# A change to a kernel

A Trainium2 kernel in raw Bass. Each change is traced through the code before it is run; then its result is given, and at the end why.

## The inputs

From the reference program:

~~~python
D_MODEL = 1024
BATCH = 1
SEQ = 512
DEPTH = 2
GRID_W = 64
CTX_LEN = 256
D_MIX = D_MODEL
F_GROUPS = 4
F_GROUP_DIM = 64
F_WIDTH = F_GROUPS * F_GROUP_DIM
MLA_HEADS = 8
QK_NOPE_DIM = 64
QK_ROPE_DIM = 32
V_HEAD_DIM = 64
MLA_WIDTH = MLA_HEADS * V_HEAD_DIM
Q_LORA_RANK = 256
KV_LORA_RANK = 128
CONV_WIDTH = D_MIX - F_WIDTH - MLA_WIDTH
CONV_KERNEL = 31
D_IN = F_WIDTH + Q_LORA_RANK + KV_LORA_RANK + QK_ROPE_DIM + 2 * CONV_WIDTH
SPLITS = (F_WIDTH,
          F_WIDTH + Q_LORA_RANK,
          F_WIDTH + Q_LORA_RANK + KV_LORA_RANK,
          F_WIDTH + Q_LORA_RANK + KV_LORA_RANK + QK_ROPE_DIM)
D_FF = 4 * D_MODEL
N_MOD = 6
ROPE_BASE = 10000.0
ROPE_AXIS_DIM = QK_ROPE_DIM // 2
ATTN_SCALE = (QK_NOPE_DIM + QK_ROPE_DIM) ** -0.5
Q_BLOCK = 128
EPS = 1e-6
HEAD_DIM = 64
ROPE_THETA = 10000.0
DIFF_HEADS = 4
DIFF_QK_DIM = HEAD_DIM
DIFF_V_DIM = 2 * HEAD_DIM
GQA_Q_HEADS = 8
GQA_KV_HEADS = 2
GQA_GROUP = GQA_Q_HEADS // GQA_KV_HEADS
SGU_DIM = D_MODEL
CONV_W = 3
def setup_inputs(seed=0):
    out = dict(first_inputs(seed))
    for name, value in second_inputs(seed + 1).items():
        if name != "x":
            out[name + "_2"] = value
    return out
def setup_inputs(seed=0):
    import zlib
    import numpy as np
    out = dict(_drawn_inputs(seed))
    spreads = {}
    factors = {'ctx': 4.949,
     'norm1_g': 4.986,
     'q_norm_g': 8.0,
     'kv_norm_g': 8.0,
     'b_dw': 8.0,
     'conv_ln_g': 6.729,
     'conv_ln_b': 8.0,
     'diff_lq1_2': 2.945,
     'diff_lk1_2': 2.75,
     'diff_lq2_2': 3.609,
     'diff_lk2_2': 3.099,
     'diff_subln_2': 4.478,
     'gqa_q_norm_2': 8.0,
     'gqa_k_norm_2': 8.0,
     'sgu_b_s_2': 2.717,
     'ffn_conv_b_2': 7.018,
     'sgu_v_norm_2': 3.3}
    for name, (base, spread) in spreads.items():
        noise = np.random.default_rng([zlib.crc32(name.encode()), seed]).standard_normal(out[name].shape)
        drawn = base * np.exp(spread * noise) if base else spread * noise
        out[name] = __import__('jax').numpy.asarray(drawn.astype(out[name].dtype))
    for name, factor in factors.items():
        out[name] = (out[name] * factor).astype(out[name].dtype)
    return out
~~~

## The kernel

This version passes the check below. Parts that the changes do not touch are left out, as marked.

~~~python
from contextlib import ExitStack
import numpy as np
import concourse.bass as bass
from concourse import mybir
F32 = mybir.dt.float32
F32R = mybir.dt.float32r
ACT = mybir.ActivationFunctionType
ALU = mybir.AluOpType
AX = mybir.AxisListType
P = 128
D = 1024
KD = D // P
NC_, NX = 256, 512
T = NC_ + NX
CTX, LAT, ALL = (0, NC_), (NC_, T), (0, T)
EPS = 1e-6
GRID_W = 64
CH = 6 * KD
TAPS = 31
# ... lines 20 to 24 left out
HD = 64
GQA_SCALE = HD ** -0.5
QUARTERS, QK = 4, 8
# ... lines 28 to 37 left out
VEC, _at = {}, 0
for _name, _size in VEC_SIZES:
    VEC[_name] = _at
# ... lines 41 to 43 left out
MLP_STEPS = 16
# ... lines 45 to 48 left out
N_BLOCK2 = 2 * N_IN[1]
# ... lines 50 to 58 left out
N_NORMED = 5
# ... lines 60 to 64 left out
MOD_TURN, MOD_DOWN = 4, 4
PAIR_LAG = 3
def two_towers(nc, a):
    ctx = ExitStack()
    with ctx:
# ... lines 70 to 72 left out
        def at(name, cols, dt=F32, offset=None):
# ... lines 74 to 86 left out
        small_w, _ = at("small_w", 4096)
        vec, _ = at("vectors", NVEC)
# ... lines 89 to 91 left out
        coef, _ = at("coefficients", 64)
        ident, _ = at("identity", P)
        ones, _ = at("ones", P)
# ... lines 95 to 97 left out
        rstd, _ = at("rstd", T)
# ... lines 99 to 101 left out
        tiny, _ = at("tiny", 64)
# ... lines 103 to 111 left out
        tmp2 = tmp[:, :].rearrange("p (s t) -> p s t", s=2)
# ... lines 113 to 129 left out
        v1 = region(5496, 6, 512)
# ... lines 131 to 136 left out
        ab = l_f[:, 1536:1536 + 3072].rearrange("p (k n) -> p k n", k=6)
# ... lines 138 to 159 left out
        def bank(b, r0=0, r1=P, c0=0, c1=512):
            return psum[r0:r1, b, c0:c1]
        def V(name, i=0, n=1):
            return vec[:, VEC[name] + i:VEC[name] + i + n]
        def M(block, chunk, k, which):
            return mod3[:, block * CH + chunk * KD + k, which:which + 1]
# ... lines 166 to 176 left out
        gained_sum, r_final = small_w[:, 1024:1536], small_w[:, 1536:2048]
        gained = small_w[:, 0:1024].rearrange("p (s t) -> p s t", s=2)
        ctx_sum = rstd[:, 0:NC_]
# ... lines 180 to 183 left out
        def sem(name):
            return ctx.enter_context(nc.semaphore(name))
# ... lines 186 to 190 left out
        m_first = [sem(f"first_modulation_landed{k}") for k in range(KD)]
# ... lines 192 to 198 left out
        drained = [sem("drained_even"), sem("drained_odd")]
# ... lines 200 to 204 left out
        const_ready = sem("const_ready")
        sq_ready = sem("norm_squares")
# ... lines 207 to 213 stand in the diff
        scaled = sem("norm_scaled")
        norm_hi = sem("norm_hi")
# ... lines 216 to 222 left out
        class Chain:
            def __init__(self, eng, s):
                self.eng, self.s, self.n, self.plus = eng, s, 0, 0
            def mark(self, ins):
                ins.then_inc(self.s, 1)
                self.n += 1
                return self.n
            def wait(self, n=None):
                self.eng.wait_ge(self.s, (self.n if n is None else n) + self.plus)
# ... lines 232 to 239 left out
        s2 = {n: sem("b2_" + n) for n in ["sq", "sum", "normed", "perm", "roped",
                                          "sub_sq", "sub_sum", "sub_ln", "sub_r", "mixed", "mix_t", "mix_hi",
                                          "mix_lo", "sv_sq", "sv_sum", "ws_r", "gated", "g_ready", "prod", "f_hi", "f_lo", "sv",
                                          "lam"]}
# ... lines 244 to 257 left out
        def pair_plan():
            pairs, groups = [], []
            turns = pvs = 0
            def group(tile, q0, kind, looks):
# ... lines 262 to 265 left out
                for j in range(2):
                    for n, (qt, kt) in enumerate(looks):
                        post = "plain" if len(looks) == 1 else ("first", "second")[n]
                        rows = [slice(64 * side, 64 * side + 64) for side in range(2)]
                        pairs.append(dict(
                            group=gr, half=j, post=post, last=j == 1 and n == len(looks) - 1,
# ... lines 272 to 293 left out
        def projections(layer):
# ... lines 295 to 299 left out
            per = len(plans[layer]) // HEADS
# ... lines 301 to 312 left out
            roped = [min(n for n, (h, g) in enumerate(seq) if h == x and g[0] == ("q", LAT)) + 1
                     for x in range(HEADS)]
            return seq, before, behind, ready, roped
# ... lines 316 to 322 stand in the diff
                    if 0 <= d - LN_FROM[layer] - 2 * g < 3]
        flat = psum[:, :, :].rearrange("p b c -> p (b c)")
# ... lines 325 to 349 left out
        def _(sp):
# ... lines 351 to 396 left out
            m0 = MOD_GROUP
            for layer in (0, 1):
# ... lines 399 to 418 left out
                n1 = n0 + IN_TILES + OUT_TILES
                per = MOD_QUARTER[layer]
# ... lines 421 to 433 left out
            for part, kk in enumerate(FFN_PARTS):
# ... lines 435 to 438 left out
                n, m0 = n + 2 * kk, m0 + kk // 2 * MOD_TURN
# ... lines 440 to 452 left out
        def _(pool):
# ... lines 454 to 470 left out
            def tap(layer, k):
                x0 = NC_ + PAD if layer else 0
                parts = [(x0, CW)] if layer else [(0, CW // 2), (CW // 2, CW)]
                for a0, a1 in parts:
                    src = u_pad[:, 1, a0 + k:a1 + k]
                    wt = V("dw", (2 * layer + 1) * TAPS + k)
                    dst = conv[:, 1, a0:a1]
                    if k == 0:
                        pooled.mark(nc.gpsimd.tensor_scalar(dst, src, wt, V("bdw", 2 * layer + 1),
                                                            ALU.mult, ALU.add))
                        continue
                    pooled.wait()
                    prod = tap_scratch[:, 0:a1 - a0]
                    pooled.mark(nc.gpsimd.tensor_scalar(prod, src, wt, None, ALU.mult))
                    pooled.wait()
                    last = nc.gpsimd.tensor_tensor(dst, dst, prod, ALU.add)
                    if k == TAPS - 1 and a1 == CW:
                        last.then_inc(tapped, 1)
                    else:
                        pooled.mark(last)
# ... lines 491 to 503 left out
        def _(act):
# ... lines 505 to 512 left out
            def ahead(n, shift=0):
                if n + 2 < N_TILES:
                    split(n + 2, shift)
            def inv_sqrt(dst, src, n, rows=P):
                chain.mark(nc.scalar.activation(dst, src, ACT.Ln, bias=tiny[0:rows, 0:1], scale=1.0 / n))
                chain.wait()
                return nc.scalar.activation(dst, dst, ACT.Exp, scale=-0.5)
            def square(v, k, cols):
                if k >= 3:
                    act.wait_ge(sq_added, 5 * sq(v) + k - 2)
                dst = rstd[:, cols[0]:cols[1]] if k == 0 else tmp2[:, k % 2, cols[0]:cols[1]]
                nc.scalar.activation(dst, res3[:, k, cols[0]:cols[1]], ACT.Square).then_inc(sq_ready, 1)
            def squares(v, cols, t, m):
                act.wait_ge(drained[t % 2], t // 2 + 1)
                square(v, m, cols)
            def square_ctx(k):
                if k >= 3:
                    act.wait_ge(sq_ctx_added, k - 2)
                nc.scalar.activation(tmp2[:, k % 2, 0:NC_] if k else ctx_sum, res3[:, k, 0:NC_],
                                     ACT.Square).then_inc(sq_ctx, 1)
            def square_gained(k):
# ... lines 534 to 540 stand in the diff
                                                scale=1.0 / D))
                chain.wait()
                x = rstd[:, cols[0]:cols[1]]
# ... lines 544 to 558 stand in the diff
                for (s0, s1), b in segs:
                    last = nc.scalar.activation(dst(s0, s1), bank(2 * (t % 2) + b, c1=s1 - s0), func)
                last.then_inc(drained[t % 2], 1)
# ... lines 562 to 568 stand in the diff
                square(0, k, ALL)
            split(0)
# ... lines 571 to 573 left out
            for layer in (0, 1):
# ... lines 575 to 622 left out
                def proj_ev(n):
                    h, group = seq[n]
                    act.wait_ge(sa["proj"], n + 1)
                    for i, (kind, (x, y)) in enumerate(group):
                        c = place_of(group, i)
                        r = 96 if kind == "q" else 64
                        dst = (qbuf if kind == "q" else kbuf)[0:r, h % 2, x:y]
                        if (kind, (x, y)) == ("q", LAT):
                            if h:
                                act.wait_ge(sa["proj_dve"], h)
                            nc.scalar.activation(rtmp[96:128, :], bank(7, 96, 128), ACT.Copy,
                                                 scale=-MLA_SCALE)
# ... lines 635 to 642 stand in the diff
                        last = nc.scalar.activation(zf[:, c, seg[0]:seg[1]],
                                                    bank(2 + c if b else 4 + c, c1=w(seg)), ACT.Copy)
# ... lines 645 to 691 left out
                def conv_silu():
                    segs = [LAT, CTX] if layer == 0 else [LAT]
                    act.wait_ge(s["ln"], 5 * len(segs))
                    for seg in segs:
                        for c in range(2):
                            last = nc.scalar.activation(conv_of(c, seg), conv_of(c, seg), ACT.Silu,
                                                        bias=V("lnb", 2 * layer + c))
# ... lines 699 to 728 left out
                n1, t1 = n0 + IN_TILES + OUT_TILES, t0 + IN_TILES + OUT_TILES
# ... lines 730 to 733 left out
                def quarter(i, last_one=False):
                    for j in range(MLP_STEPS):
# ... lines 736 to 741 left out
                        if j < 8:
                            t = t1 + j
                            act.wait_ge(tile_done, i * MLP_STEPS + (n1 + j + 1))
# ... lines 745 to 750 left out
                            act.wait_ge(drained[t % 2], i * 8 + (t // 2 + 1))
                            nc.scalar.activation(hid_hi3[:, j, c0:c1], tmp2[:, j % 2, c0:c1], ACT.Copy)\
                              .then_inc(hid_hi, 1)
                            if last_one and layer:
# ... lines 755 to 786 stand in the diff
                name, idx = QK_ORDER[j]
                if name == "q":
                    nc.scalar.activation(q2[:, idx, :], bank(2 * ((t2 + j) % 2) + 1), ACT.Identity,
                                         scale=1.0 if j < N_NORMED else -GQA_SCALE)\
                      .then_inc(drained[(t2 + j) % 2], 1)
                else:
                    copy_out(t2 + j, lambda x, y: k2[:, idx, x:y], ALL)
                if 1 <= j <= N_NORMED:
# ... lines 795 to 798 left out
                    inv_sqrt(inverse(sg), sums(sg), HD).then_inc(s2["sub_r"], 1)
                if j < N_NORMED:
                    seg = LAT if name == "q" else ALL
                    act.wait_ge(drained[(t2 + j) % 2], (t2 + j) // 2 + 1)
# ... lines 803 to 808 stand in the diff
                act.wait_ge(tile_done, n0 + j + 1)
                if c in (0, 2):
# ... lines 811 to 820 left out
                nc.scalar.activation(dst, src, ACT.Copy).then_inc(drained[t % 2], 1)
            act.wait_ge(s2["lam"], 2)
            nc.scalar.activation(coef[:, 0:2], bank(7, c1=2), ACT.Exp).then_inc(s2["lam"], 1)
            sa = att[2]
            def pair_exp(d):
                for side in range(2):
# ... lines 827 to 834 left out
                    nc.scalar.activation(p_slot(i % 4).rearrange("p (b c) -> p b c", b=2),
                                         psum[:, 2 * side:2 * side + 2, 0:384], ACT.Exp,
                                         bias=tiny[:, 4 + i % 4:5 + i % 4], scale=-1.0,
# ... lines 838 to 859 left out
            for d in range(n_pairs + 2):
# ... lines 861 to 865 left out
                if d in SUB_AT:
# ... lines 867 to 870 left out
                    nc.scalar.activation(rstd[:, 0:NX], bank(7), ACT.Ln, bias=tiny[:, 0:1],
                                         scale=1.0 / P).then_inc(s2["sub_ln"], 1)
# ... lines 873 to 996 left out
        def _(pe):
# ... lines 998 to 1049 left out
            def norm(v, cols):
                pe.wait_ge(sq_added, 5 * sq(v) + 5)
                for (s0, s1), dst in sum_banks(cols):
                    pe.matmul(dst, ones[:, :], rstd[:, s0:s1], start=True, stop=False)
                for k in (6, 7):
                    pe.wait_ge(sq_ready, 8 * sq(v) + k + 1)
                    for (s0, s1), dst in sum_banks(cols):
                        mm = pe.matmul(dst, ones[:, :], tmp2[:, k % 2, s0:s1], start=False, stop=k == 7)
                mm.then_inc(sum_ready, 1)
# ... lines 1059 to 1077 left out
            for layer in (0, 1):
# ... lines 1079 to 1266 left out
                n1, t1 = n0 + IN_TILES + OUT_TILES, t0 + IN_TILES + OUT_TILES
# ... lines 1268 to 1270 left out
                def quarter(i, first=False):
# ... lines 1272 to 1274 left out
                    for j in range(2 if first else 0, MLP_STEPS):
                        n, t = n1 + j, t1 + j
                        pe.wait_ge(lo_ready, i * MLP_STEPS + (n + 1))
                        pe.wait_ge(drained[t % 2], i * 8 + t // 2)
                        hi_, lo_ = (hi3, lo3) if j < 8 else (hid_hi3, hid_lo3)
                        for k in range(8):
                            if j == 8:
                                pe.wait_ge(hid_ready, i * 8 + (e0 + k + 1))
                            for q, (wt, x) in enumerate(((whi3, hi_), (whi3, lo_), (wlo3, hi_))):
                                for (s0, s1), b in both(cols):
                                    mm = pe.matmul(bank(2 * (t % 2) + b, c1=s1 - s0), wt[:, n % 2, k, :],
                                                   x[:, k, s0:s1], start=(k == 0 and q == 0),
                                                   stop=(k == 7 and q == 2))
                        mm.then_inc(tile_done, 1)
# ... lines 1289 to 1301 stand in the diff
                name, idx = QK_ORDER[j]
                pe.wait_ge(s2["sq"], j + 1)
                for (s0, s1), dst in sum_banks(LAT if name == "q" else ALL):
                    mm = pe.matmul(dst, halves[:, :], tmp2[:, 0, s0:s1], start=True, stop=True)
                mm.then_inc(s2["sum"], 1)
            def swap_pairs(j):
# ... lines 1308 to 1310 left out
                else:
                    t = t2 + j
                    pe.wait_ge(drained[t % 2], t // 2 + 1)
# ... lines 1314 to 1510 left out
            norm(v, LAT)
        @block.vector
# ... lines 1513 to 1521 stand in the diff
                    for (s0, s1), b in segs:
                        last = nc.vector.scalar_tensor_tensor(
                            lo3[:, k, s0:s1], tmp2[:, k % 2, s0:s1], shifts(k, 1 - b),
                            hi3[:, k, s0:s1].bitcast(F32), ALU.add, ALU.subtract)
                    last.then_inc(norm_out, 1)
                for k in range(KD):
                    if k >= 2:
                        dve.wait_ge(norm_out, 8 * o + k - 1)
# ... lines 1530 to 1539 stand in the diff
                if k in (0, KD - 2, KD - 1):
                    return
                dve.wait_ge(sq_ready, 8 * sq(v) + k + 1)
                if k > 1:
                    dve.wait_ge(sq_added, 5 * sq(v) + k - 1)
                x = rstd[:, cols[0]:cols[1]]
                nc.vector.tensor_tensor(x, x, tmp2[:, k % 2, cols[0]:cols[1]], ALU.add)\
                  .then_inc(sq_added, 1)
# ... lines 1548 to 1552 left out
                    dve.wait_ge(added, k - 1)
                nc.vector.tensor_tensor(x, x, slot, ALU.add).then_inc(added, 1)
# ... lines 1555 to 1560 stand in the diff
                                               ALU.mult, ALU.mult).then_inc(done, 1)
            def gain_table(dst, name, i, block_, chunk, w_):
                for which in range(w_):
                    last = nc.vector.scalar_tensor_tensor(
                        coef[:, dst + 8 * which:dst + 8 * which + 8],
                        mod3[:, block_ * CH + chunk * KD:block_ * CH + chunk * KD + KD, which],
                        1.0, V(name, i, KD), ALU.add, ALU.mult)
                    chain.mark(last)
                chain.wait()
            def add_residual(t, m, cols, block_, chunk):
                for (s0, s1), b in both(cols):
                    last = nc.vector.scalar_tensor_tensor(
                        res3[:, m, s0:s1], bank(2 * (t % 2) + b, c1=s1 - s0),
                        M(block_, chunk, m, 1 - b), res3[:, m, s0:s1], ALU.mult, ALU.add)
                last.then_inc(drained[t % 2], 1)
            def mod_tile(m, q, both_, shift=0):
                j = m % MOD_RING
                w_tile = mod_w[:, j * 1024:(j + 1) * 1024]
                dve.wait_ge(m_landed[j], shift * 8 + 16 * ((m - MOD_GROUP) // MOD_RING + 1))
                if both_:
                    if half[0]:
                        dve.wait_ge(mod_half, half[0] + (half[1] if half[1] is not None else 0))
                    nc.vector.tensor_tensor_reduce(
                        rtmp_b, w_tile, cvec[:, D:2 * D], 1.0, 0.0, ALU.mult, ALU.add,
                        dots[:, MOD_GROUP + q:MOD_GROUP + q + 1]).then_inc(mod_half, 1)
                    half[0] += 1
                    dve.wait_ge(mod_half, half[0] + (half[1] if half[1] is not None else 0))
                nc.vector.tensor_tensor_reduce(
                    w_tile, w_tile, cvec[:, 0:D], 1.0, 0.0, ALU.mult, ALU.add,
                    dots[:, q:q + 1]).then_inc(mod_done, 1)
            half = [0, None]
            def mod_out(m, count, group, both_):
                dve.wait_ge(mod_done, m + (count - MOD_GROUP))
                for which in range(1 + both_):
                    last = nc.vector.tensor_tensor(
                        mod[:, bass.ds(m * 2, 2 * count)].rearrange("p (m v) -> p m v", v=2)[:, :, which],
                        dots[:, which * MOD_GROUP:which * MOD_GROUP + count],
                        vec[:, bass.ds(m + VEC["bias"], count)], ALU.add)
# ... lines 1599 to 1604 stand in the diff
                add_square(0, k, ALL)
            dve.wait_ge(first_summed, 1)
# ... lines 1607 to 1610 left out
            for which in range(2):
                last = nc.vector.tensor_tensor(
# ... lines 1613 to 1617 left out
            m0, group = MOD_GROUP, 1
            v = 0
            for layer in (0, 1):
                s = m1[layer]
# ... lines 1622 to 1628 stand in the diff
                if layer == 0:
                    dve.wait_ge(loaded, 16 * 5)
# ... lines 1631 to 1637 left out
                nc.vector.tensor_copy(kbuf[64:96, 0, 0:NC_], bank(b, 0, 32, 0, NC_))\
                  .then_inc(drained[t % 2], 1)
                chain.wait()
                dve.wait_ge(drained[t % 2], t // 2 + 1)
                chain.mark(nc.vector.tensor_tensor(kx, kx, rtmp[64:96, :], ALU.add))
                chain.wait()
# ... lines 1644 to 1650 left out
                def tap(k):
                    if k:
                        chain.wait(last_tap[0])
                    dst = conv[:, 0, x0:CW]
                    src = u_pad[:, 0, x0 + k:CW + k]
                    wt = V("dw", 2 * layer * TAPS + k)
                    if k == 0:
                        ins = nc.vector.tensor_scalar(dst, src, wt, V("bdw", 2 * layer), ALU.mult, ALU.add)
                    else:
                        ins = nc.vector.scalar_tensor_tensor(dst, src, wt, dst, ALU.mult, ALU.add)
                    if k == TAPS - 1:
                        ins.then_inc(s["u_ready"], 1)
                    else:
                        last_tap[0] = chain.mark(ins)
                def gated(k):
# ... lines 1666 to 1668 left out
                    for seg, b in both(cols):
                        o = PAD if seg == CTX else PAD + NC_ + PAD
                        last = nc.vector.tensor_tensor(u_pad[:, k, o:o + w(seg)],
                                                       bank(2 * (t % 2) + b, c1=w(seg)),
                                                       sgate[:, k, seg[0]:seg[1]], ALU.mult)
                    last.then_inc(drained[t % 2], 1)
# ... lines 1675 to 1686 left out
                if MOD_IN[layer]:
                    mod_out(m0, MOD_IN[layer], group, True)
                    m0 += MOD_IN[layer]
# ... lines 1690 to 1696 stand in the diff
                for k in range(2):
# ... lines 1698 to 1712 stand in the diff
                        last = nc.vector.tensor_tensor(lo3[:, m, seg[0]:seg[1]],
                                                       bank(m if b else 6 + m, c1=w(seg)),
# ... lines 1715 to 1720 left out
                per = n_units // HEADS
# ... lines 1722 to 1746 left out
                def pv_lo(u):
# ... lines 1748 to 1750 left out
                    for half in range(2):
                        x = un["q0"] + half * P
                        last = nc.vector.tensor_tensor(
# ... lines 1754 to 1757 left out
                def dve_ln(g, seg, stage):
                    if stage == 0:
                        dve.wait_ge(s["u_ready"], g + 2)
                        for c in range(2):
                            last = nc.vector.scalar_tensor_tensor(
# ... lines 1763 to 1765 left out
                    elif stage == 2:
                        dve.wait_ge(s["ln"], 5 * g + 4)
                        for c in range(2):
                            last = nc.vector.scalar_tensor_tensor(
                                conv_of(c, seg), conv_of(c, seg), V("lng", 2 * layer + c),
# ... lines 1771 to 1777 stand in the diff
                    if d < n_units:
                        weigh(d)
                    if d + 1 < n_units:
                        minimum(d + 1)
                    if (d + 1) % per == 0 and 2 <= (d + 1) // per + 1 < HEADS:
# ... lines 1783 to 1789 stand in the diff
                        pv_lo(d - 1)
                for m in range(2):
                    dve.wait_ge(s["p_hi"], m + 1)
                    for seg, b in both(cols):
                        last = nc.vector.tensor_tensor(lo3[:, 6 + m, seg[0]:seg[1]], p_out(m, seg),
# ... lines 1795 to 1812 left out
                n1, t1 = n0 + IN_TILES + OUT_TILES, t0 + IN_TILES + OUT_TILES
                for i in (0, 1):
                    dve.wait_ge(drained[i], t1 // 2)
# ... lines 1816 to 1819 left out
                per = MOD_QUARTER[layer]
                def quarter(i, last_one=False):
                    half[1] = i * per
                    def low(j):
                        dve.wait_ge(hid_hi, i * 8 + (e0 + j + 1))
                        nc.vector.tensor_tensor(hid_lo3[:, j, c0:c1], tmp2[:, j % 2, c0:c1],
                                                hid_hi3[:, j, c0:c1].bitcast(F32), ALU.subtract)\
# ... lines 1827 to 1832 stand in the diff
                                add_ctx(7)
                            mod_tile(m0 + 7, 7, True, shift=i * per)
                        dve.wait_ge(tile_done, i * MLP_STEPS + (n1 + j + 1))
                        if j < 8:
                            dve.wait_ge(relued, i * 8 + (e0 + j + 1))
                            for (s0, s1), b in both(cols):
                                x = tmp2[:, j % 2, s0:s1]
                                last = nc.vector.tensor_tensor(x, bank(2 * (t % 2) + b, c1=s1 - s0), x,
                                                               ALU.mult)
                            last.then_inc(drained[t % 2], 1)
# ... lines 1843 to 1846 left out
                        else:
                            dve.wait_ge(drained[t % 2], i * 8 + (t // 2 - 3))
                            add_residual(t, j - 8, cols, layer, 5)
                            if last_one and j > 8:
                                add_square(v, j - 9, cols)
                                if layer:
                                    add_gained(j - 9)
                        if j < per and j != 7:
# ... lines 1855 to 1863 stand in the diff
                half[0] = half0
                quarter(QUARTERS - 1, last_one=True)
                half[0] += (QUARTERS - 1) * per
                half[1] = None
                m0 += QUARTERS * per
                group += QUARTERS
# ... lines 1870 to 1896 stand in the diff
                if name == "q":
                    x, r, g = q2[:, idx, :], rstd[:, NC_:T], coef[:, 7:8]
# ... lines 1899 to 1904 stand in the diff
                if j:
# ... lines 1906 to 1908 left out
                chain.mark(nc.vector.tensor_tensor(x, x, rope3[:, 0, :], ALU.mult))
                chain.wait()
# ... lines 1911 to 1917 stand in the diff
                if 3 <= j < 3 + KD:
                    final_norm(j - 3, "fin1", r_final, final_out)
            rope_tile(QK_TILES - 2)
            rope_tile(QK_TILES - 1)
            dve.wait_ge(s2["lam"], 3)
            chain.mark(nc.vector.tensor_tensor(coef[:, 5:6], coef[:, 1:2], coef[:, 0:1], ALU.subtract))
            chain.wait()
            nc.vector.tensor_scalar(coef[:, 4:5], coef[:, 5:6], -LAM_INIT, None, ALU.add)\
              .then_inc(s2["lam"], 1)
            dve.wait_ge(s2["lam"], 4)
            chain.mark(nc.vector.tensor_scalar(coef[:, 6:7], V("subln"), 1.0 - LAM_INIT, None, ALU.mult))
            chain.wait()
# ... lines 1930 to 1997 left out
            def ffn(layer, tb, m0=None, group=None):
                nf = N_FFN[layer]
                pair0 = 0
                for part, kk in enumerate(FFN_PARTS):
# ... lines 2002 to 2004 left out
                    with dve.Fori(0, kk // 2) as i:
                        for j in range(4):
# ... lines 2007 to 2016 left out
                            nc.vector.scalar_tensor_tensor(
                                x[:, 0:NX - 1], bank(2 * (t % 2) + 1, c0=1, c1=NX),
                                vec[:, bass.ds(i * 4 + (col + 88), 1)], x[:, 0:NX - 1],
                                ALU.mult, ALU.add).then_inc(drained[t % 2], 1)
                            if is_up:
                                dve.wait_ge(s2["f_hi"], i * 2 + (e0 + q + 1))
                                dve.wait_ge(drained[t % 2], i * 2 + (t // 2 + 1))
# ... lines 2024 to 2026 left out
                                nc.vector.tensor_tensor(
# ... lines 2028 to 2037 stand in the diff
                    for m in range(8):
                        if m0 is not None and part and 1 <= m <= MOD_DOWN:
# ... lines 2040 to 2049 left out
                        if part:
                            dve.wait_ge(drained[t % 2], t // 2 - 3)
# ... lines 2052 to 2122 left out
def stream_tiles(i):
# ... lines 2124 to 2143 left out
    q1, q2, k1, k2, va, qb, kb, vb = 0, 256, 512, 768, 1024, 1536, 2048, 2176
# ... lines 2145 to 2203 left out
    lam = np.stack([i[f"diff_{n}_2"][0] for n in ("lq1", "lq2", "lk1", "lk2")], 1)
# ... lines 2205 to 2207 left out
        for tap in range(3):
# ... lines 2209 to 2231 left out
        inv = 10000.0 ** (-np.arange(n, dtype=np.float32) / n)
        return np.concatenate([row[:, None] * inv, col[:, None] * inv], 1).T
    a1 = angles(8)
    c1, s1 = np.cos(a1), np.sin(a1)
    cos1, sin1 = np.concatenate([c1, c1]), np.concatenate([-s1, s1])
    a2 = angles(16)
    c2, s2 = np.cos(a2), np.sin(a2)
# ... lines 2239 to 2264 left out
        small_w=np.stack([small_weights(i, l) for l in (0, 1)]),
# ... lines 2266 to 2281 left out
~~~

## The check

Each version is built for the chip and then run in the instruction-level simulator with its race detector on. The run must end, and the outputs must be finite and agree with the reference within bounds. A version can fail by a data race, a semaphore race, a deadlock, NaN or inf, wrong values, a read of memory that it has not written, or a refusal by the build. The simulator fills memory that was never written with NaN and refuses most reads of bytes that still belong to an earlier tile.

## Change 1, to the kernel above

~~~diff
--- before.py
+++ after.py
@@ -207,7 +207,6 @@
         sq_added = sem("norm_squares_added")
         sq_ctx, sq_ctx_added = sem("context_squares"), sem("context_squares_added")
         sq_gain, sq_gain_added = sem("gained_squares"), sem("gained_squares_added")
-        final_mean = sem("gained_mean")
         final_out = sem("first_tower_out")
         sum_ready = sem("norm_sums")
         rstd_ready = sem("rstd_ready")
@@ -316,7 +315,7 @@
         def place_of(group, i):
             return sum(w(x) for _, x in group[:i])
         LN_FROM = (19, 12)
-        EARLY_TAPS = (14, 26)
+        EARLY_TAPS = ((0, 24), (15, TAPS))
         def ln_stages(layer, d):
             segs = [LAT, CTX] if layer == 0 else [LAT]
             return [(g, seg, d - LN_FROM[layer] - 2 * g) for g, seg in enumerate(segs)
@@ -534,7 +533,7 @@
                 if k >= 3:
                     act.wait_ge(sq_gain_added, k - 2)
                 nc.scalar.activation(gained[:, k % 2, :] if k else gained_sum, res3[:, k, NC_:T],
-                                     ACT.Square, scale=V("fin1", k)).then_inc(sq_gain, 1)
+                                     ACT.Square, scale=coef[:, 32 + k:33 + k]).then_inc(sq_gain, 1)
             def norm(v, cols, shifts):
                 act.wait_ge(sum_ready, v + 1)
                 chain.mark(nc.scalar.activation(inverse(cols), sums(cols), ACT.Ln, bias=tiny[:, 0:1],
@@ -544,15 +543,18 @@
                 nc.scalar.activation(x, x, ACT.Exp, scale=-0.5).then_inc(rstd_ready, 1)
                 if shifts is not None:
                     shifted(cols, shifts)
-            def shifted(cols, shifts):
+            def shifted(cols, shifts, k0=0, k1=KD, between=None):
                 segs = both(cols)
-                for k in range(KD):
+                for k in range(k0, k1):
                     act.wait_ge(scaled, 8 * hi_v[0] + k + 1)
                     for (s0, s1), b in segs:
                         last = nc.scalar.activation(hi3[:, k, s0:s1], tmp2[:, k % 2, s0:s1],
                                                     ACT.Identity, bias=shifts(k, 1 - b))
                     last.then_inc(norm_hi, 1)
-                hi_v[0] += 1
+                    if between:
+                        between(k)
+                if k1 == KD:
+                    hi_v[0] += 1
             hi_v = [0]
             def copy_out(t, dst, cols, func=ACT.Copy):
                 segs = both(cols)
@@ -562,7 +564,7 @@
             act.dma_start(res3, a["tokens"]).then_inc(res_landed, 16)
             act.dma_start(vec[:, :], a["vectors"]).then_inc(vec_landed, 16)
             act.wait_ge(columns_landed, 16)
-            act.wait_ge(const_ready, 3)
+            act.wait_ge(const_ready, 4)
             nc.scalar.activation(c_cols[:, :, 0:2], c_raw, ACT.Silu).then_inc(columns_ready, 1)
             act.wait_ge(res_landed, 16)
             for k in range(KD):
@@ -635,8 +637,16 @@
                         last = nc.scalar.activation(dst, bank(7, 0, r, c, c + y - x), ACT.Copy,
                                                     scale=-MLA_SCALE if kind == "q" else 1.0)
                     last.then_inc(sa["proj_act"], 1)
-                for n in range(4):
-                    proj_ev(n)
+                for k in range(6):
+                    act.wait_ge(s["v_mm"], k + 1)
+                    nc.scalar.activation(v1[:, k, :], bank(6 + k % 2), ACT.Copy).then_inc(s["v_cp"], 1)
+                toks = range(0 if layer == 0 else 2, 6)
+                for i, k in enumerate(toks):
+                    act.wait_ge(s["ab_mm"], i + 1)
+                    nc.scalar.activation(ab[:, k, :], bank(i % 2), ACT.Copy).then_inc(s["ab_cp"], 1)
+                    if 1 <= i <= 3:
+                        proj_ev(i - 1)
+                proj_ev(3)
                 for c in range(2):
                     act.wait_ge(s["y_mm"], c + 1)
                     for seg, b in both(cols):
@@ -755,32 +765,51 @@
                                 if j == 0:
                                     act.wait_ge(late["context2"], 16)
                                 square_ctx(j)
+                if layer:
+                    g = coef[:, 32:40]
+                    chain.mark(nc.scalar.activation(g, V("fin1", 0, KD), ACT.Square))
+                    chain.wait()
+                    chain.mark(nc.scalar.activation(g, g, ACT.Ln, bias=tiny[:, 0:1]))
+                    chain.wait()
+                    chain.mark(nc.scalar.activation(g, g, ACT.Exp, scale=0.5))
+                    chain.wait()
                 with act.Fori(0, QUARTERS - 1) as i:
                     quarter(i)
                 quarter(QUARTERS - 1, last_one=True)
-                squares(v, cols, t1 + QUARTERS * MLP_STEPS - 1, 7)
                 if layer:
+                    t = t1 + QUARTERS * MLP_STEPS - 1
+                    act.wait_ge(drained[t % 2], t // 2 + 1)
                     square_gained(7)
-                ahead(n1 + QUARTERS * MLP_STEPS - 1)
+                    square(v, 7, cols)
+                else:
+                    squares(v, cols, t1 + QUARTERS * MLP_STEPS - 1, 7)
+                    ahead(n1 + QUARTERS * MLP_STEPS - 1)
             t2 = 2 * (IN_TILES + OUT_TILES + 64)
-            v = 5
-            act.wait_ge(sum_ready, v)
-            chain.mark(nc.scalar.activation(r_final, bank(5), ACT.Ln, bias=tiny[:, 0:1], scale=1.0 / D))
-            act.wait_ge(sum_ready, v + 1)
-            chain.mark(nc.scalar.activation(ctx_sum, bank(6, c1=NC_), ACT.Ln, bias=tiny[:, 0:1],
-                                            scale=1.0 / D))
+            n0 = N_BLOCK2
+            act.wait_ge(sum_ready, 5)
+            chain.mark(nc.scalar.activation(gained_sum, bank(4), ACT.Ln, bias=tiny[:, 1:2], scale=1.0 / D))
             chain.wait()
-            nc.scalar.activation(r_final, r_final, ACT.Exp, scale=-0.5).then_inc(rstd_ready, 1)
-            chain.mark(nc.scalar.activation(ctx_sum, ctx_sum, ACT.Exp, scale=-0.5))
-            act.wait_ge(final_mean, 2)
-            x = rstd[:, NC_:T]
-            chain.mark(nc.scalar.activation(x, x, ACT.Ln, bias=tiny[:, 0:1], scale=1.0 / D))
-            chain.wait()
-            nc.scalar.activation(x, x, ACT.Exp, scale=-0.5).then_inc(rstd_ready, 1)
-            n0 = N_BLOCK2
-            shifted(LAT, lambda k, which: M(2, 0, k, which))
-            shifted(CTX, lambda k, which: M(2, 0, k, which))
-            v += 1
+            nc.scalar.activation(gained_sum, gained_sum, ACT.Exp, scale=-0.5).then_inc(rstd_ready, 1)
+            ahead(n0 - 1)
+            def own_rstd(k):
+                if k == 1:
+                    act.wait_ge(sum_ready, 6)
+                    chain.mark(nc.scalar.activation(r_final, bank(5), ACT.Ln, bias=tiny[:, 0:1],
+                                                    scale=1.0 / D))
+                elif k == 2:
+                    chain.wait()
+                    chain.mark(nc.scalar.activation(r_final, r_final, ACT.Exp, scale=-0.5))
+                elif k == 3:
+                    chain.mark(nc.scalar.activation(ctx_sum, bank(6, c1=NC_), ACT.Ln,
+                                                    bias=tiny[:, 0:1], scale=1.0 / D))
+                elif k == 4:
+                    chain.wait()
+                    nc.scalar.activation(ctx_sum, ctx_sum, ACT.Exp, scale=-0.5).then_inc(rstd_ready, 1)
+            def shift2(k, which):
+                return M(2, 0, k, which)
+            shifted(LAT, shift2, between=own_rstd)
+            shifted(CTX, shift2, 0, 2)
+            v = 6
             for j in range(QK_TILES):
                 ahead(n0 + j)
                 act.wait_ge(tile_done, n0 + j + 1)
@@ -803,6 +832,8 @@
                     src = q2[:, idx, :] if name == "q" else k2[:, idx, :]
                     nc.scalar.activation(tmp2[:, 0, seg[0]:seg[1]], src, ACT.Square)\
                       .then_inc(s2["sq"], 1)
+                if j < 3:
+                    shifted(CTX, shift2, (2, 3, 6)[j], (3, 6, KD)[j])
             for c in range(V_TILES):
                 j = QK_TILES + c
                 ahead(n0 + j)
@@ -1289,13 +1320,21 @@
                 quarter(0, first=True)
                 with pe.Fori(1, QUARTERS) as i:
                     quarter(i)
-            norm(v, LAT)
-            v += 1
             pe.wait_ge(sq_ctx_added, 7)
             pe.matmul(bank(6, c1=NC_), ones[:, :], ctx_sum, start=True, stop=True)
-            pe.wait_ge(sq_gain_added, 7)
-            pe.matmul(bank(4), ones[:, :], gained_sum, start=True, stop=True).then_inc(sum_ready, 1)
-            v += 1
+            pe.wait_ge(sq_added, 5 * v + 5)
+            pe.matmul(bank(5), ones[:, :], rstd[:, NC_:T], start=True, stop=False)
+            pe.wait_ge(sq_gain_added, 5)
+            pe.matmul(bank(4), ones[:, :], gained_sum, start=True, stop=False)
+            for k in (6, 7):
+                pe.wait_ge(sq_gain, k + 1)
+                mm = pe.matmul(bank(4), ones[:, :], gained[:, k % 2, :], start=False, stop=k == 7)
+                if k == 7:
+                    mm.then_inc(sum_ready, 1)
+                pe.wait_ge(sq_ready, 8 * v + k + 1)
+                mm = pe.matmul(bank(5), ones[:, :], tmp2[:, k % 2, NC_:T], start=False, stop=k == 7)
+            mm.then_inc(sum_ready, 1)
+            v += 2
             n0 = N_BLOCK2
             t2 = 2 * (IN_TILES + OUT_TILES + 64)
             def block_sum(j):
@@ -1513,9 +1552,10 @@
         def _(dve):
             chain = Chain(dve, d_chain)
             out_v = [0]
-            def norm(v, cols, gains, shifts):
+            def norm(v, cols, gains, shifts, between=None):
                 segs = both(cols)
                 o = out_v[0]
+                inv = rstd if v != 4 else small_w[:, 1024 - NC_:1536]
                 dve.wait_ge(rstd_ready, v + 1)
                 def low(k):
                     dve.wait_ge(norm_hi, 8 * o + k + 1)
@@ -1530,10 +1570,12 @@
                     for (s0, s1), b in segs:
                         last = nc.vector.scalar_tensor_tensor(
                             tmp2[:, k % 2, s0:s1], res3[:, k, s0:s1], gains(k, 1 - b),
-                            rstd[:, s0:s1], ALU.mult, ALU.mult)
+                            inv[:, s0:s1], ALU.mult, ALU.mult)
                     last.then_inc(scaled, 1)
                     if k:
                         low(k - 1)
+                    if between:
+                        between(k)
                 low(KD - 1)
                 out_v[0] += 1
             def add_square(v, k, cols):
@@ -1555,6 +1597,8 @@
             def add_ctx(k):
                 add_beside(k, sq_ctx, sq_ctx_added, ctx_sum, tmp2[:, k % 2, 0:NC_])
             def add_gained(k):
+                if k > 5:
+                    return
                 add_beside(k, sq_gain, sq_gain_added, gained_sum, gained[:, k % 2, :])
             def final_norm(k, name, r, done):
                 nc.vector.scalar_tensor_tensor(res3[:, k, NC_:T], res3[:, k, NC_:T], V(name, k), r,
@@ -1599,6 +1643,7 @@
                 last.then_inc(mod_drained, 1)
                 dve.wait_ge(mod_drained, group + 1)
             nc.vector.memset(tiny[:, 0:1], EPS).then_inc(const_ready, 1)
+            nc.vector.memset(tiny[:, 1:2], EPS * EPS).then_inc(const_ready, 1)
             nc.vector.memset(ones[:, :], 1.0).then_inc(const_ready, 1)
             nc.vector.memset(h_f[:, 0:256], 0.0).then_inc(const_ready, 1)
             for k in range(KD):
@@ -1622,7 +1667,8 @@
                 n0 = N_IN[layer]
                 t0 = layer * (IN_TILES + OUT_TILES + 64)
                 cols = ALL if layer == 0 else LAT
-                gain_table(8, "norm1", 8 * layer, layer, 1, 2)
+                if layer == 0:
+                    gain_table(8, "norm1", 0, 0, 1, 2)
                 norm(v, ALL, lambda k, which: coef[:, 8 + 8 * which + k:9 + 8 * which + k],
                      lambda k, which: M(layer, 0, k, which))
                 v += 1
@@ -1690,7 +1736,7 @@
                     group += 1
                 for i in (0, 1):
                     dve.wait_ge(drained[i], (t0 + 6) // 2)
-                for k in range(EARLY_TAPS[layer] * 3 // 4):
+                for k in range(EARLY_TAPS[layer][0]):
                     tap(k)
                 dve.wait_ge(s["lora_sums"], 2)
                 c0, c1 = cols
@@ -1698,15 +1744,8 @@
                     nc.vector.scalar_tensor_tensor(cq[:, k, c0:c1], cq[:, k, c0:c1],
                                                    V("qn", 2 * layer + k), rstd[:, c0:c1],
                                                    ALU.mult, ALU.mult).then_inc(s["lora_ready"], 1)
-                for k in range(EARLY_TAPS[layer] * 3 // 4, EARLY_TAPS[layer]):
+                for k in range(*EARLY_TAPS[layer]):
                     tap(k)
-                for k in range(6):
-                    dve.wait_ge(s["v_mm"], k + 1)
-                    nc.vector.tensor_copy(v1[:, k, :], bank(6 + k % 2)).then_inc(s["v_cp"], 1)
-                toks = range(0 if layer == 0 else 2, 6)
-                for i, k in enumerate(toks):
-                    dve.wait_ge(s["ab_mm"], i + 1)
-                    nc.vector.tensor_copy(ab[:, k, :], bank(i % 2)).then_inc(s["ab_cp"], 1)
                 for m in range(2):
                     dve.wait_ge(s["f_hi"], m + 1)
                     for seg, b in both(cols):
@@ -1771,7 +1810,7 @@
                                 ckv[:, 0, 0:w(seg)], ALU.mult, ALU.mult)
                         last.then_inc(s["ln"], 1)
                 tap_loops = LN_FROM[layer]
-                rest = TAPS - EARLY_TAPS[layer]
+                rest = TAPS - EARLY_TAPS[layer][1]
                 minimum(0)
                 rope_q(1)
                 for d in range(n_units + 1):
@@ -1783,7 +1822,7 @@
                         rope_q((d + 1) // per + 1)
                     if d < tap_loops:
                         for k in range(rest * d // tap_loops, rest * (d + 1) // tap_loops):
-                            tap(EARLY_TAPS[layer] + k)
+                            tap(EARLY_TAPS[layer][1] + k)
                     for x in ln_stages(layer, d):
                         dve_ln(*x)
                     if d:
@@ -1827,6 +1866,16 @@
                           .then_inc(hid_ready, 1)
                     for j in range(MLP_STEPS):
                         t = t1 + j
+                        if j == 12:
+                            mod_out(i * per + m0, per, i + group, True)
+                        if j == 2 and last_one:
+                            if layer:
+                                gain_table(8, "mixn", 0, 2, 1, 2)
+                                chain.mark(nc.vector.tensor_tensor(coef[:, 8:16], coef[:, 8:16],
+                                                                   V("fin1", 0, KD), ALU.mult))
+                                chain.wait()
+                            else:
+                                gain_table(8, "norm1", 8, 1, 1, 2)
                         if j == 8:
                             low(7)
                             if last_one and layer:
@@ -1855,9 +1904,6 @@
                             mod_tile(m0 + j, j, True, shift=i * per)
                     if last_one:
                         add_square(v, 7, cols)
-                        if layer:
-                            add_gained(7)
-                    mod_out(i * per + m0, per, i + group, True)
                 half0 = half[0]
                 with dve.Fori(0, QUARTERS - 1) as i:
                     quarter(i)
@@ -1870,27 +1916,11 @@
             t2 = 2 * (IN_TILES + OUT_TILES + 64)
             for i in (0, 1):
                 dve.wait_ge(drained[i], t2 // 2)
-            gain_table(8, "mixn", 0, 2, 1, 2)
-            chain.mark(nc.vector.tensor_tensor(coef[:, 8:16], coef[:, 8:16], V("fin1", 0, KD), ALU.mult))
-            dve.wait_ge(rstd_ready, v + 1)
-            x = rstd[:, NC_:T]
-            nc.vector.tensor_tensor(x, r_final, r_final, ALU.mult).then_inc(final_mean, 1)
-            dve.wait_ge(final_mean, 1)
-            nc.vector.tensor_tensor(x, bank(4), x, ALU.mult).then_inc(final_mean, 1)
-            v += 1
             n0 = N_BLOCK2
-            dve.wait_ge(rstd_ready, v + 1)
-            chain.mark(nc.vector.tensor_tensor(x, x, r_final, ALU.mult))
-            chain.wait()
-            for seg in (LAT, CTX):
-                norm(v, seg, lambda k, which: coef[:, 8 + 8 * which + k:9 + 8 * which + k],
-                     lambda k, which: M(2, 0, k, which))
-            v += 1
-            chain.mark(nc.vector.tensor_scalar(coef[:, 7:8], V("gq"), -GQA_SCALE, None, ALU.mult))
-            chain.wait()
-            nc.vector.tensor_tensor(coef[0:HD, 2:4], vec[0:HD, VEC["lam"]:VEC["lam"] + 2],
-                                    vec[0:HD, VEC["lam"] + 2:VEC["lam"] + 4], ALU.mult)\
-              .then_inc(s2["lam"], 1)
+            def border_gain(k, which):
+                return coef[:, 8 + 8 * which + k:9 + 8 * which + k]
+            def border_shift(k, which):
+                return M(2, 0, k, which)
             def scale_heads(j):
                 name, idx = QK_ORDER[j]
                 dve.wait_ge(s2["sub_r"], j + 1)
@@ -1899,6 +1929,16 @@
                 else:
                     x, r, g = k2[:, idx, :], rstd[:, :], V("gk")
                 nc.vector.scalar_tensor_tensor(x, x, g, r, ALU.mult, ALU.mult).then_inc(s2["normed"], 1)
+            dve.wait_ge(sum_ready, 6)
+            norm(4, LAT, border_gain, border_shift)
+            chain.mark(nc.vector.tensor_scalar(coef[:, 7:8], V("gq"), -GQA_SCALE, None, ALU.mult))
+            chain.wait()
+            nc.vector.tensor_tensor(coef[0:HD, 2:4], vec[0:HD, VEC["lam"]:VEC["lam"] + 2],
+                                    vec[0:HD, VEC["lam"] + 2:VEC["lam"] + 4], ALU.mult)\
+              .then_inc(s2["lam"], 1)
+            norm(5, CTX, border_gain, border_shift,
+                 between=lambda k: scale_heads(0) if k == 5 else None)
+            v = 6
             def rope_tile(j):
                 name, idx = QK_ORDER[j]
                 dve.wait_ge(s2["perm"], j + 1)
@@ -1911,7 +1951,7 @@
                 nc.vector.tensor_tensor(x, x, rtmp[:, :], ALU.add).then_inc(s2["roped"], 1)
             dve.wait_ge(late["rope2"], 16)
             for j in range(QK_TILES):
-                if 1 <= j <= N_NORMED:
+                if 2 <= j <= N_NORMED:
                     scale_heads(j - 1)
                 if j >= 2:
                     rope_tile(j - 2)
@@ -2028,10 +2068,11 @@
                                     hid_lo_f[:, bass.ds(i * 2 * NX + q * NX, NX)], prods[:, q, :],
                                     hid_hi_f[:, bass.ds(i * 2 * NX + q * NX, NX)].bitcast(F32),
                                     ALU.subtract).then_inc(hid_ready, 1)
-                            if m0 is not None:
-                                mod_tile(m0 + j, j, False, shift=i * MOD_TURN)
-                        if m0 is not None:
-                            mod_out(i * MOD_TURN + m0, MOD_TURN, i + group, False)
+                            elif m0 is not None:
+                                for m in (j, j + 1):
+                                    mod_tile(m0 + m, m, False, shift=i * MOD_TURN)
+                                if q:
+                                    mod_out(i * MOD_TURN + m0, MOD_TURN, i + group, False)
                     if m0 is not None:
                         m0 += kk // 2 * MOD_TURN
                         group += kk // 2
~~~

### Trace

**Step 1. Hunks in order.**
- `final_mean` is deleted.
- `EARLY_TAPS` becomes ranges.
- `square_gained` scales by `coef[:, 32+k]`.
- ACT `shifted` takes a k range and `between`.
- ACT waits `const_ready` 4.
- ACT takes the `v1` copies (banks 6, 7) and `ab` copies (banks 0, 1), interleaved with `proj_ev`.
- ACT fills `coef[:, 32:40]`, reorders the last squares, puts the combined inverse in `gained_sum`, and splits the CTX shifts over the first QK tiles.
- PE forms banks 6, 4, 5 and posts `sum_ready` 5 and 6.
- DVE `norm` gets `inv` and `between`, and `add_gained` stops at k = 5.
- A new memset fills `tiny[:, 1:2]`.
- The `mixn` gain table and layer 1's `norm1` gain table move into `quarter`, and `mod_out` moves within it from the end to j = 12.
- `scale_heads(0)` moves into the CTX norm.
- The FFN `mod_tile` calls pair up.

**Step 2. Does the new formula keep the value?** The old result was r·(r²S + e)^(-1/2), with r = (m+e)^(-1/2) and S = mean(g²x²). Multiplied out this is (S + e·m + e²)^(-1/2). The new table is Square, then Ln with bias `tiny[:, 0:1]` = e, then Exp at 0.5, so it holds sqrt(g²+e). Squares scaled by it average to S + e·m, and the final Ln adds `tiny[:, 1:2]` = `EPS * EPS`. The two are identical. Each ACT table step has `chain.mark` and `chain.wait`, so no stale scale is read.

**Step 3. Can `coef[:, 32:40]` or `tiny[:, 1:2]` be clobbered?** The printed tables use columns 8 to 23, and 0 to 7 hold small scalars. The MLP norm's table call is left out. If it reached 32:40, ACT's write would still follow that norm's shifts, which wait `scaled`, and a latent-only norm reads only which = 0. Printed code uses `tiny` at column 0 and columns 4 to 7. Another user of column 1 would be on unseen lines. ACT waits `const_ready` 4, which covers all four memsets.

**Step 4. Gained squares.** `add_gained(j - 9)` runs for k = 0 to 6, and k = 6 returns at `if k > 5`. `sq_gain_added` must reach 5, as it reached 7 before with k to 7. `square_gained(6)` waits 4, so slot 0 is free after k = 4. `square_gained(7)` waits 5, so slot 1 is free after k = 5. PE waits 5 before reading `gained_sum`, then `sq_gain` 7 and 8 for slots 0 and 1. Every square is counted once.

**Step 5. PE sums.** At v = 4, `5 * v + 5` is 25 and the `sq_ready` waits are 39 and 40. The old call used `sq(v)`, whose body is left out; four norms precede, so sq(4) = 4 fits. The bank 4 and bank 5 groups interleave. The Trainium skill's PSUM page says the start flag clears bits within one bank, so neither disturbs the other. Bank 4 posts 5, bank 5 posts 6, and bank 6 was issued earlier. The tensor page states that matmuls complete in program order, so `sum_ready` 6 covers all three.

**Step 6. Does DVE's first norm read the right bytes?** `inv` is `small_w[:, 768:1536]`, and with s0 = 256, s1 = 768 it reads 1024:1536, exactly `gained_sum`. It waits `rstd_ready` 5, posted by ACT's final Exp there. `dve.wait_ge(sum_ready, 6)` protects the `tmp2` slots PE was still reading.

**Step 7. Is `r_final` ready for `final_norm`?** Its Exp at k = 2 is only marked. At k = 4 `chain.wait()` covers that Exp and the Ln of `ctx_sum`, and only then is `rstd_ready` 6 posted. DVE's `norm(5, ...)` waits 6, and `final_norm` comes later. That closes the missing increment.

**Step 8. Does the split CTX shift deadlock?** Let counts be relative to the CTX norm.
- ACT does k = 0, 1 before the tile loop. DVE reaches scaled(2), low(1), scaled(3), then low(2) waits for hi 3.
- ACT at j = 0 does k = 2. DVE does low(2), scaled(4), then low(3) waits for hi 4.
- ACT at j = 1 first posts `sub_r` 1, then does k = 3, 4, 5. The k = 5 trip needs scaled(5), which DVE issues before low(4). DVE then runs `scale_heads(0)` with `sub_r` 1 already posted.
- ACT at j = 2 can meet a `normed` 1 requirement, already supplied. DVE issues scaled(6) and low(5); low(6) waits for hi 7. ACT's k = 6, 7 end the norm.

`hi_v` rises once, at `k1 == KD`. The remaining condition is that the first three tiles need no CTX. The order list and PE waits are left out. `SUB` placement fits query tiles first, and `norm` was already split into LAT and CTX. No printed line makes a cycle.

**Step 9. Overlapping bytes there.** Query squares write `tmp2[:, 0, 256:768]` and head inverses write `rstd[:, 256:768]`. The CTX norm uses columns 0:256 of both. A key tile's square over ALL follows `tile_done`, whose matmuls consume the complete CTX output. Banks 5 and 6 are read by `own_rstd` before ACT posts the first `s2["sq"]`, so `block_sum(0)` cannot overwrite them. `coef[:, 7:8]` is written and waited for before `norm(5, ...)`.

**Step 10. `v1`, `ab` and projections.** ACT takes six v copies, then ab 0, ab 1, proj 0, ab 2, proj 1, ab 3, proj 2, the rest, proj 3. Layer 1 has four ab copies, so i = 1, 2, 3 all occur and four projections result. Could PE order proj 1 before ab 0 and lock? The PE lines are left out; the printed interleave alone shows no cycle. Copies from PSUM by ACT are legal. `ab` spans columns 1536 to 4608 of `l_f`; DVE's `lo3` writes at m = 0, 1 and 6, 7 stay outside it.

**Step 11. Taps.** Layer 0 runs range(0), range(0, 24), then 7 in the loop: 31. Layer 1 runs 0 to 14, 15 to 30, then rest = 0: 31. `u_ready` still gets its one tap increment, only sooner.

**Step 12. Moved modulation.** `mod_tile(m0 + 7, 7, ...)` at j = 8 is unconditional, so `per` is at least 8. Chunk 5 must exist before quarter 0, putting m0 at 48 or 96 or beyond. Three quarters then cover at least 24 more tiles, so block 1 or 2 chunk 1 exists by the last quarter's j = 2. `mod_out` at j = 12 follows tiles 0 to 11, and waits `mod_drained`. Columns 8:24 have no norm reading them during the MLP.

**Step 13. FFN pairs.** The `elif` belongs to `if is_up`. The up tile finishes a product, so it is second: j = 0 takes tiles 0, 1, and j = 2 takes 2, 3 and, with q = 1, `mod_out`. Four tiles per trip, as before.

**Step 14. Weighing.** No fault follows from printed lines. The riskiest new access is `final_norm`'s read of `r_final`, closed by `chain.wait()` at k = 4 ahead of `rstd_ready` 6. The leftover risk is a deadlock from unseen PE order in steps 8 and 10. The forecast is a pass.

Verdict before the run: it passes the check (chance of passing: 75 in 100).

### Result

The version passed the check. It also gave the right result on a Trainium2 chip.

## Why change 1 passed

A near version failed with a data race:

~~~text
RaceCondition: Single-core race (core 0)
WRITE(scratch_70) without proper synchronization with prior op READ(scratch_70) which is PE instruction #7189, but this WRITE is only synchronized with PE instructions through #7187.
Prior Instruction I-10777 :  PE Matmult wait:S[norm_squares]>=39 out=[dt.float32@psum_set+2560:[[4096, 128], [1, 512]]] in=[dt.float32@scratch_70_set+256:[[1536, 128], [1, 512]], dt.float32@ones_65_set:[[128, 128], [1, 128]]] start_tensor_calc=False stop_tensor_calc=False tile_size=(128, 128) tile_position=(0, 0) 
[cut]
~~~

From that version to this one:

~~~diff
--- before.py
+++ after.py
@@ -1323,4 +1323,6 @@
             pe.wait_ge(sq_ctx_added, 7)
             pe.matmul(bank(6, c1=NC_), ones[:, :], ctx_sum, start=True, stop=True)
+            pe.wait_ge(sq_added, 5 * v + 5)
+            pe.matmul(bank(5), ones[:, :], rstd[:, NC_:T], start=True, stop=False)
             pe.wait_ge(sq_gain_added, 5)
             pe.matmul(bank(4), ones[:, :], gained_sum, start=True, stop=False)
@@ -1328,6 +1330,9 @@
                 pe.wait_ge(sq_gain, k + 1)
                 mm = pe.matmul(bank(4), ones[:, :], gained[:, k % 2, :], start=False, stop=k == 7)
+                if k == 7:
+                    mm.then_inc(sum_ready, 1)
+                pe.wait_ge(sq_ready, 8 * v + k + 1)
+                mm = pe.matmul(bank(5), ones[:, :], tmp2[:, k % 2, NC_:T], start=False, stop=k == 7)
             mm.then_inc(sum_ready, 1)
-            norm(v, LAT)
             v += 2
             n0 = N_BLOCK2
@@ -1925,4 +1930,5 @@
                     x, r, g = k2[:, idx, :], rstd[:, :], V("gk")
                 nc.vector.scalar_tensor_tensor(x, x, g, r, ALU.mult, ALU.mult).then_inc(s2["normed"], 1)
+            dve.wait_ge(sum_ready, 6)
             norm(4, LAT, border_gain, border_shift)
             chain.mark(nc.vector.tensor_scalar(coef[:, 7:8], V("gq"), -GQA_SCALE, None, ALU.mult))
~~~

The easiest break is the scratch shared by the last norm sums and the first scaling of the next norm. PE reads `tmp2[:, k % 2, NC_:T]` for bank 5 while DVE's `norm(4, ...)` begins by writing `tmp2[:, k % 2, s0:s1]`. Its own wait, `rstd_ready` 5, follows only `sum_ready` 5, the bank 4 group. The line that keeps it right is `dve.wait_ge(sum_ready, 6)`: that increment sits on the last bank 5 matmul, and the tensor page states that matmuls complete in program order.

The near version posted `sum_ready` 5 after bank 4, then issued `norm(v, LAT)`, with no wait for 6 before DVE's norm. Its message names PE #7189, reading `scratch_70` with `norm_squares`>=39 into bank 5 (2560 = 5 × 512), and a write ordered only through #7187. 39 = 8 × 4 + 6 + 1, so the read is k = 6, slot 0. The writer is cut; likely it is DVE's k = 0 scaling. The repaired order also issues that k = 6 read ahead of the post of 5, so there the wait for 6 guards the k = 7 read of slot 1. The deciding rule is from the code and message: a write by another engine must be ordered after the last read, as by a wait for an increment on that reading matmul or on a later matmul.

In the kernel before the change the order held because `norm(v, LAT)` posted first, and DVE's scaling followed `rstd_ready` posts that came after it.

The trace in hindsight. The forecast was right. Step 6 decided it, naming `dve.wait_ge(sum_ready, 6)` as what protects the slots; step 14 instead ranked the `r_final` read riskiest. One remark is too wide: step 11's "only sooner" holds for layer 1, but in layer 0 the last tap falls in trip d = 18 both before and after the change. Step 5's doubt about `sq(4)` closes: the message's 39 is 8 × 4 + 7. Steps 8 and 10 left PE order and `QK_ORDER` unseen; the pass shows no deadlock there. Step 8's remark that "`SUB` placement fits query tiles first", step 12's tacit premise that tiles 0 to 11 are all of a quarter's tiles (which needs `per` at most 12) and step 13's placing of the up tile rested on guesses about left-out lines.

To carry over. When two sum groups have a post each and a consumer now starts on the first post, check that its first scratch write also waits for the post that follows the second group's last read of that scratch.
